# A change to a kernel

A Trainium2 kernel in Tile. Each change is traced through the code before it is run; then its result is given, and at the end why.

## The inputs

From the reference program:

~~~python
D_MODEL = 1024
BATCH = 1
SEQ = 1024
DEPTH = 1
N_META = 16
CHUNK = 128
Q_BLOCK = 128
PAD = CHUNK - N_META
D_SSD = 2 * D_MODEL
SSD_HEAD_DIM = 64
H_SSD = D_SSD // SSD_HEAD_DIM
SSD_GROUPS = 4
D_STATE = 128
CONV_K = 4
CONV_DIM = D_SSD + 2 * SSD_GROUPS * D_STATE
H_ATT = 16
ATT_HEAD_DIM = 64
D_ATT = H_ATT * ATT_HEAD_DIM
N_COLS = D_SSD + CONV_DIM + H_SSD + D_ATT + 3 * D_ATT + H_ATT + 2 * D_MODEL
EPS = 1e-6
PLE_DIM = 256
HEAD_DIM = 64
DIFF_HEADS = 4
DIFF_QK = 2 * HEAD_DIM
DIFF_V = 2 * HEAD_DIM
DIFF_WIDTH = DIFF_HEADS * DIFF_V
DIL_HEADS = 8
DIL_WIDTH = DIL_HEADS * HEAD_DIM
DIL_PATTERNS = ((128, 1), (512, 4), (2048, 16))
MIX_WIDTH = DIFF_WIDTH + DIL_WIDTH
NORM_EPS = 1e-6
MASK_VALUE = -1e30
IN_SPLIT_SIZES = (
    DIFF_HEADS * DIFF_QK,
    DIFF_HEADS * DIFF_QK,
    DIFF_WIDTH,
    DIL_WIDTH,
    DIL_WIDTH,
    DIL_WIDTH,
    MIX_WIDTH,
)
IN_WIDTH = sum(IN_SPLIT_SIZES)
_drawn_inputs = setup_inputs
def setup_inputs(seed=0):
    out = dict(first_inputs(seed))
    for name, value in second_inputs(seed + 1).items():
        if name != "x":
            out[name + "_2"] = value
    return out
def setup_inputs(seed=0):
    import zlib
    import numpy as np
    out = dict(_drawn_inputs(seed))
    spreads = {}
    factors = {'mix_norm_g_2': 6.635,
     'diff_q_norm_g_2': 8.0,
     'diff_k_norm_g_2': 8.0,
     'lambda_q1_2': 6.07,
     'lambda_k1_2': 4.399,
     'lambda_k2_2': 3.909,
     'diff_sub_norm_g_2': 8.0,
     'dil_q_norm_g_2': 8.0,
     'dil_k_norm_g_2': 8.0,
     'ple_norm_g_2': 8.0}
    for name, (base, spread) in spreads.items():
        noise = np.random.default_rng([zlib.crc32(name.encode()), seed]).standard_normal(out[name].shape)
        drawn = base * np.exp(spread * noise) if base else spread * noise
        out[name] = __import__('jax').numpy.asarray(drawn.astype(out[name].dtype))
    for name, factor in factors.items():
        out[name] = (out[name] * factor).astype(out[name].dtype)
    return out
~~~

## The kernel

This version passes the check below. Parts that the changes do not touch are left out, as marked.

~~~python
from contextlib import ExitStack
import numpy as np
import concourse.bass as bass
import concourse.tile as tile
from concourse import mybir
from concourse._compat import with_exitstack
F32 = mybir.dt.float32
F32R = mybir.dt.float32r
BF16 = mybir.dt.bfloat16
AF = mybir.ActivationFunctionType
ALU = mybir.AluOpType
AX = mybir.AxisListType
T = 1024
META = 16
L = T + META
D = 1024
KD = D // 128
SLOT = 1044
EPS = 1e-6
BIG = 1e30
HUGE = 3e38
DIFF_SLOPES = [2.0 ** (-2 * (h + 1)) for h in range(4)]
DIL_SLOPES = [2.0 ** (-(h + 1)) for h in range(8)]
LAM_INIT = 0.2
PIECES_L = [(0, 348), (348, 696), (696, 1040)]
PIECES_T = [(16, 528), (528, 1040)]
MARK = lambda name: None
PARAM_COLS = {}
def _param_layout():
    off = 0
    for name, n in (("norm_pre", 8), ("mix", 8), ("ple", 8), ("conv_w", 96), ("conv_b", 24),
                    ("d_skip", 16), ("ssd_norm", 16), ("gate_bias", 16), ("dqg", 1), ("dkg", 1),
                    ("bqg", 1), ("bkg", 1), ("sub", 1), ("b48", 1), ("sgn", 1)):
        PARAM_COLS[name] = (off, off + n)
        off += n
    return off
NPARAM = _param_layout()
ROW_POST = (0, 1024)
ROW_ALOG = (1024, 1056)
ROW_LAM = (1056, 1312)
NROW = 1312
class Kern:
    def __init__(self, ctx, tc, t, out):
        self.tc, self.nc, self.t, self.out = tc, tc.nc, t, out
        self.big = ctx.enter_context(tc.tile_pool(name="big", bufs=41))
        self.cst = ctx.enter_context(tc.tile_pool(name="cst", bufs=1))
        self.sm = ctx.enter_context(tc.tile_pool(name="sm", bufs=2))
        self.dr = ctx.enter_context(tc.tile_pool(name="dr", bufs=1, space=bass.MemoryType.DRAM))
        self.ps = ctx.enter_context(tc.tile_pool(name="ps", bufs=1, space=bass.MemoryType.PSUM))
        self.n = 0
    def slot(self, name, dt=F32, w=SLOT):
        self.n += 1
        return self.big.tile([128, w], dt, tag="big", name=f"{name}_{self.n}")
    def bank(self):
        return self.ps.tile([128, 512], F32, tag="bank", name="bank", bufs=8)
    def pslot(self, name):
        a, b = PARAM_COLS[name]
        return self.params[:, a:b]
    def mm3(self, ps, lh, ll, rh, rl, start, stop):
        te = self.nc.tensor
        te.matmul(ps, lh, rh, start=start, stop=False)
        te.matmul(ps, lh, rl, start=False, stop=False)
        te.matmul(ps, ll, rh, start=False, stop=stop)
    def split_sb(self, src, hi, lo):
        self.nc.scalar.activation(out=hi, in_=src, func=AF.Copy)
        self.nc.gpsimd.tensor_tensor(out=lo, in0=src, in1=hi.bitcast(F32), op=ALU.subtract)
    def split_ps(self, src, hi, lo, scale=1.0):
        nc = self.nc
        nc.scalar.activation(out=hi, in_=src, func=AF.Copy, scale=scale)
        if scale == 1.0:
            nc.vector.tensor_tensor(out=lo, in0=src, in1=hi.bitcast(F32), op=ALU.subtract)
        else:
            nc.vector.scalar_tensor_tensor(out=lo, in0=src, scalar=scale, in1=hi.bitcast(F32),
                                           op0=ALU.mult, op1=ALU.subtract)
    def plan(self, strips):
        self.wq = strips
        self.wi = 0
        self.wraw = {}
        self.wsp = {}
    def _wload(self, i):
        if i < len(self.wq) and i not in self.wraw and i not in self.wsp:
            key, ap = self.wq[i]
            w = ap.shape[1] * ap.shape[2]
            raw = self.slot("wraw", w=w)
            self.nc.sync.dma_start(out=raw, in_=ap.rearrange("p k c -> p (k c)"))
            self.wraw[i] = raw
    def _wsplit(self, i):
        if i < len(self.wq) and i not in self.wsp:
            self._wload(i)
            raw = self.wraw.pop(i)
            w = raw.shape[1]
            hi = self.slot("whi", F32R, w)
            lo = self.slot("wlo", F32R, w)
            self.split_sb(raw, hi, lo)
            self.wsp[i] = (hi, lo)
    def strip(self, key):
        i = self.wi
        assert self.wq[i][0] == key, (self.wq[i][0], key)
        self.wi += 1
        self._wsplit(i)
        self._wload(i + 1)
        self._wsplit(i + 1)
        self._wload(i + 2)
        hi, lo = self.wsp.pop(i)
        c = self.wq[i][1].shape[2]
        return (hi.rearrange("p (k c) -> p k c", c=c), lo.rearrange("p (k c) -> p k c", c=c))
    def project(self, key, act, pieces, consume, m=128, late=None):
        wh, wl = self.strip(key)
        nk = wh.shape[1]
        for n, (c0, c1) in enumerate(pieces):
            if n and late:
                late()
            ps = self.bank()
            for k in range(nk):
                uh, ul = act(k, c0, c1)
                self.mm3(ps[:m, :c1 - c0], wh[:, k, :m], wl[:, k, :m], uh, ul, k == 0, k == nk - 1)
            consume(ps[:m, :c1 - c0], c0, c1)
            yield 3 * nk * (c1 - c0) / 2.4
    def consts(self):
        nc, t = self.nc, self.t
        cm = self.cst.tile([128, 5, 128], F32, name="cm")
        nc.sync.dma_start(out=cm, in_=t["cm"])
        self.ident, self.U, self.Ls, self.blk, fm = (cm[:, i, :] for i in range(5))
        self.identb = self.cst.tile([128, 128], BF16, name="identb")
        self.maskb = self.cst.tile([128, 128], BF16, name="maskb")
        nc.vector.tensor_copy(out=self.identb, in_=self.ident)
        nc.vector.tensor_copy(out=self.maskb, in_=fm)
        self.ones = self.cst.tile([128, 128], F32, name="ones")
        nc.vector.memset(self.ones, 1.0)
        self.params = self.cst.tile([128, NPARAM], F32, name="params")
        nc.sync.dma_start(out=self.params, in_=t["params"])
        self.alog = self.cst.tile([128, 32], F32, name="alog")
        nc.sync.dma_start(out=self.alog, in_=t["rows"][ROW_ALOG[0]:ROW_ALOG[1]].partition_broadcast(128))
        self.eps = self.cst.tile([128, 1], F32, name="eps")
        nc.vector.memset(self.eps, EPS)
        a, b = PARAM_COLS["conv_w"]
        self.cwh = self.cst.tile([128, 120], F32, name="cwh")
        nc.vector.tensor_scalar(out=self.cwh, in0=self.params[:, a:a + 120], scalar1=0.5, scalar2=None,
                                op0=ALU.mult)
        self.gbh = self.cst.tile([128, 16], F32, name="gbh")
        nc.vector.tensor_scalar(out=self.gbh, in0=self.pslot("gate_bias"), scalar1=0.5, scalar2=None, op0=ALU.mult)
        self.sb48 = self.cst.tile([48, 1], F32, name="sb48")
        nc.vector.tensor_tensor(out=self.sb48, in0=self.pslot("b48")[:48], in1=self.pslot("sgn")[:48],
                                op=ALU.mult)
    def rstd(self, out, ss, n):
        self.nc.scalar.activation(out=out, in_=ss, func=AF.Sqrt, scale=1.0 / n, bias=self.eps[:ss.shape[0]])
        self.nc.vector.reciprocal(out=out, in_=out)
    def u1(self, k, c0, c1):
        return self.uh[k][:, c0:c1], self.ul[k][:, c0:c1]
    def u2(self, k, c0, c1):
        return halves(self.u2t, k, c0, c1)
    def normed_T(self, tiles, gain, act, col0):
        nc = self.nc
        for k in range(KD):
            ps = self.bank()
            w = 0
            for x in tiles:
                r = x.shape[0]
                nc.tensor.transpose(ps[:, w:w + r], x[:, k * 128:(k + 1) * 128], self.ident[:r, :r])
                w += r
            h, l = act(k, col0, col0 + w)
            nc.scalar.activation(out=h, in_=ps[:, :w], func=AF.Copy, scale=gain[:, k:k + 1])
            nc.vector.scalar_tensor_tensor(out=l, in0=ps[:, :w], scalar=gain[:, k:k + 1],
                                           in1=h.bitcast(F32), op0=ALU.mult, op1=ALU.subtract)
    def prologue(self):
# ... lines 166 to 170 left out
        ss = self.cst.tile([128, 9], F32, name="ss0")
# ... lines 172 to 190 left out
    def dt_f(self):
# ... lines 192 to 194 left out
        def consume(ps, c0, c1):
            nc.scalar.activation(out=raw[:48, c0:c1], in_=ps, func=AF.Identity, scale=sgn[:48], bias=self.sb48)
        yield from self.project("w48", self.u1, PIECES_L, consume, m=48)
        ps = self.bank()
# ... lines 199 to 201 left out
        x = cst.tile([128, 9, 48], F32, name="dtx")
# ... lines 203 to 209 left out
        V = nc.vector
        V.tensor_scalar(out=z, in0=e, scalar1=2.0, scalar2=None, op0=ALU.add)
        V.reciprocal(out=z, in_=z)
        V.tensor_tensor(out=z, in0=z, in1=e, op=ALU.mult)
        V.tensor_tensor(out=e, in0=z, in1=z, op=ALU.mult)
        V.tensor_scalar(out=q, in0=e, scalar1=1.0 / 17, scalar2=None, op0=ALU.mult)
        for n in (15, 13, 11, 9, 7, 5, 3):
            V.scalar_tensor_tensor(out=q, in0=q, scalar=1.0 / n, in1=e, op0=ALU.add, op1=ALU.mult)
        V.scalar_tensor_tensor(out=q, in0=q, scalar=1.0, in1=z, op0=ALU.add, op1=ALU.mult)
        V.tensor_scalar(out=x, in0=x, scalar1=0.0, scalar2=None, op0=ALU.max)
        sp = x
        V.scalar_tensor_tensor(out=sp, in0=q, scalar=2.0, in1=x, op0=ALU.mult, op1=ALU.add)
        self.sp = sp
        yield 2000
        ps = self.bank()
        te = nc.tensor
# ... lines 226 to 230 left out
        V.tensor_copy(out=tot[:, 1:, :], in_=ps[:, 128:256].rearrange("p (b h) -> p b h", h=16))
        V.tensor_copy(out=tot[:, 0, :], in_=ps[:, 272:288])
# ... lines 233 to 235 left out
        V.tensor_tensor(out=csp[:, 1:, :], in0=tot[:, :8, :], in1=ps[:, 0:128].rearrange("p (b h) -> p b h", h=16),
                        op=ALU.add)
        V.tensor_copy(out=csp[:16, 0, :], in_=ps[:16, 256:272])
# ... lines 239 to 248 left out
        self.d_csp = self.dr.tile([16, L], F32, name="d_csp")
        nc.sync.dma_start(out=self.d_csp, in_=row[:16, :L])
        yield 2000
        ea = cst.tile([128, 32], F32, name="ea")
        nc.scalar.activation(out=ea, in_=self.alog, func=AF.Exp)
        adt = self.slot("adt", w=288).rearrange("p (b c) -> p b c", c=32)
        V.scalar_tensor_tensor(out=adt, in0=sp[:, :, 0:32], scalar=-1.0,
                               in1=ea.unsqueeze(1).to_broadcast([128, 9, 32]), op0=ALU.mult, op1=ALU.mult)
        ps = self.bank()
        te.matmul(ps[:, 0:256], self.U, adt[:, 1:9, :])
        te.matmul(ps[:, 256:512], self.Ls, adt[:, 1:9, :])
        self.acs = cst.tile([128, 8, 32], F32, name="acs")
        V.tensor_copy(out=self.acs, in_=ps[:, 0:256].rearrange("p (c h) -> p c h", h=32))
        dec = cst.tile([128, 9, 32], F32, name="dec")
        nc.scalar.activation(out=dec[:, 1:, :], in_=ps[:, 256:512].rearrange("p (c h) -> p c h", h=32), func=AF.Exp)
        ps = self.bank()
        te.matmul(ps[:16, 0:32], self.Ls[:16, :16], adt[:16, 0, :])
        nc.scalar.activation(out=dec[:16, 0, :], in_=ps[:16, 0:32], func=AF.Exp)
        self.dec = dec
        arow = self.slot("arow")
# ... lines 269 to 273 left out
        self.d_acs = self.dr.tile([8, 32, 128], F32, name="d_acs")
# ... lines 275 to 278 left out
    def blkcols(b):
        return (0, 16) if b == 0 else (16 + 128 * (b - 1), 128)
    def stack_q(self, src, stacks, c0, c1, scale):
        nc = self.nc
        for j, st in enumerate(stacks):
            a, b = (0, 64) if j == 0 else (64, 128)
            hi = st[0][a:b, c0:c1]
            nc.scalar.activation(out=hi, in_=src[a:b], func=AF.Copy, scale=scale)
            nc.vector.scalar_tensor_tensor(out=st[1][a:b, c0:c1], in0=src[a:b], scalar=scale,
                                           in1=hi.bitcast(F32), op0=ALU.mult, op1=ALU.subtract)
    def move_q(self, stacks, n):
        for j, st in enumerate(stacks):
            a, b = ((0, 64), (64, 128))[j]
            o, p = ((64, 128), (0, 64))[j]
            self.nc.sync.dma_start(out=st[0][o:p, :n].bitcast(F32), in_=st[1][a:b, :n].bitcast(F32))
    def move_k(self, stacks, n):
        for j, st in enumerate(stacks):
            a, b = ((0, 64), (64, 128))[j]
            o, p = ((64, 128), (0, 64))[j]
            self.nc.sync.dma_start(out=st[0][o:p, :n].bitcast(F32), in_=st[1][a:b, :n].bitcast(F32))
            self.nc.sync.dma_start(out=st[1][o:p, :n].bitcast(F32), in_=st[0][a:b, :n].bitcast(F32))
    def v_tokens(self, vT, blocks):
# ... lines 301 to 304 left out
        real = [b for b in blocks if b[1] == 128]
        for g in range(0, len(real), 4):
            ps = self.bank()
            for n, (c0, w) in enumerate(real[g:g + 4]):
                nc.tensor.transpose(ps[:, n * 128:(n + 1) * 128], vT[:, c0:c0 + 128], self.ident)
            nc.scalar.activation(out=v[:, g * 128:g * 128 + 512], in_=ps, func=AF.Copy)
        if len(real) < len(blocks):
            vm = self.sm.tile([16, 128], F32, tag="vm", name="vm", bufs=2)
# ... lines 313 to 316 left out
    def fox_project(self, p, st):
        nc = self.nc
        k = [(self.slot("kx", F32R), self.slot("ky", F32R)) for _ in range(2)]
        yield from self.project(("k", p), self.u1, PIECES_L,
                                lambda ps, c0, c1: self.stack_q(ps, k, c0, c1, 1.0))
        self.move_k(k, L)
        st["k"] = k
        q = [(self.slot("qs", F32R), self.slot("qt", F32R)) for _ in range(2)]
        yield from self.project(("q", p), self.u1, PIECES_T,
                                lambda ps, c0, c1: self.stack_q(ps, q, c0 - 16, c1 - 16, -0.125))
        self.move_q(q, T)
        st["q"] = [s[0] for s in q]
        del q
        vT = self.slot("vT")
        yield from self.project(("v", p), self.u1, PIECES_L,
                                lambda ps, c0, c1: nc.scalar.activation(out=vT[:, c0:c1], in_=ps, func=AF.Copy))
        st["vT"] = vT
    def fox_gate(self, p, st):
        zs = self.slot("zs", w=T)
        st["zs"] = zs
        yield from self.project(("za", p), self.u1, PIECES_T,
                                lambda ps, c0, c1: self.silu2(ps, zs[:, c0 - 16:c1 - 16]))
    def silu2(self, ps, out):
        nc = self.nc
        nc.scalar.activation(out=out, in_=ps, func=AF.Tanh, scale=0.5)
        nc.vector.scalar_tensor_tensor(out=out, in0=out, scalar=1.0, in1=ps, op0=ALU.add, op1=ALU.mult)
    @staticmethod
    def pipeline(n, A, B, C):
        yield A(0)
        for i in range(n):
            if i + 1 < n:
                yield A(i + 1)
            if i + 1 == n:
                yield None
            if i:
                yield C(i - 1)
            yield B(i)
        yield C(n - 1)
    def fox_attend(self, p, st):
        nc, te = self.nc, self.nc.tensor
        cb = []
        for j in range(2):
            c = self.ph.tile([128, L], F32, tag="cb", name="cb", bufs=2)
            nc.sync.dma_start(out=c, in_=self.d_csp[2 * p + j].partition_broadcast(128))
            cb.append(c)
        st["v"], st["vm"] = self.v_tokens(st.pop("vT"), [self.blkcols(b) for b in range(9)])
        y = self.slot("y", w=T)
        Ns, PTs, O = {}, {}, [None]
        def A(i):
            W = 16 + 128 * (i + 1)
            npc = -(-W // 512)
            w = -(-W // npc)
            w += w % 2
            Ns[i] = []
            for j in range(2):
                N = self.slot("N")
                mn = self.sm.tile([128, 3], F32, tag="mn", name="mn", bufs=4)
                qt = st["q"][j][:, i * 128:(i + 1) * 128]
                for c in range(npc):
                    s0, s1 = c * w, min(W, c * w + w)
                    S = self.bank()
                    S = S[:, :s1 - s0]
                    last = c == npc - 1
                    te.matmul(S, qt, st["k"][j][0][:, s0:s1], start=True, stop=False)
                    te.matmul(S, qt, st["k"][j][1][:, s0:s1], start=False, stop=not last)
                    if last:
                        te.matmul(S[:, s1 - s0 - 128:], self.identb, self.maskb, start=False, stop=True)
                    nc.vector.tensor_tensor_reduce(
                        out=N[:, s0:s1], in0=cb[j][:, s0:s1], in1=S, scale=1.0,
                        scalar=mn[:, c - 1:c] if c else HUGE, op0=ALU.add, op1=ALU.min, accum_out=mn[:, c:c + 1])
                nc.scalar.activation(out=N[:, :W], in_=N[:, :W], func=AF.Exp, scale=-1.0, bias=mn[:, npc - 1:npc],
                                     accum_out=self.lall[:, 2 * p + j, i:i + 1])
                Ns[i].append(N)
            return 4 * max(W, 512) / 2.4
        def B(i):
            PTs[i] = []
            for j in range(2):
                pt = self.slot("pt", w=1024)
                pm = self.sm.tile([16, 128], F32, tag="pm", name="pm", bufs=4)
                N = Ns[i][j]
                ps = self.bank()
                te.transpose(ps[:16, :128], N[:, 0:16], self.ident)
                nc.vector.tensor_copy(out=pm, in_=ps[:16, :128])
                self.transposes(N, 16, i + 1, pt)
                PTs[i].append((pt, pm))
            del Ns[i]
            return 2 * (i + 2) * 109
        def C(i):
            if i % 4 == 0:
                O[0] = self.bank()
            for b in range(i + 2):
                for j in range(2):
                    pt, pm = PTs[i][j]
                    o = O[0][64 * j:64 * j + 64, (i % 4) * 128:(i % 4 + 1) * 128]
                    c = slice(64 * j, 64 * j + 64)
                    if b == 0:
                        te.matmul(o, st["vm"][:, c], pm, start=True, stop=False)
                    else:
                        te.matmul(o, st["v"][:, b - 1, c], pt[:, (b - 1) * 128:b * 128], start=False, stop=b == i + 1)
            del PTs[i]
            if i % 4 == 3:
                c = slice((i - 3) * 128, (i + 1) * 128)
                nc.vector.scalar_tensor_tensor(out=y[:, c], in0=O[0], scalar=0.5, in1=st["zs"][:, c], op0=ALU.mult,
                                               op1=ALU.mult)
            return (i + 2) * 110
        yield from self.pipeline(8, A, B, C)
        nc.sync.dma_start(out=self.d_yatt[p], in_=y)
    def transposes(self, N, off, nb, pt):
        nc = self.nc
        for g in range(0, nb, 4):
            n = min(4, nb - g)
            ps = self.bank()
            for b in range(n):
                c = off + (g + b) * 128
                nc.tensor.transpose(ps[:, b * 128:(b + 1) * 128], N[:, c:c + 128], self.ident)
            self.evac(pt[:, g * 128:(g + n) * 128], ps[:, :n * 128])
    def evac(self, out, ps):
        self.ev = getattr(self, "ev", 0) + 1
        if self.ev % 2:
            self.nc.scalar.activation(out=out, in_=ps, func=AF.Copy)
        else:
            self.nc.vector.tensor_copy(out=out, in_=ps)
    def conv_strip(self, j):
        nc, V = self.nc, self.nc.vector
        raw = self.slot("raw")
        nc.vector.memset(raw[:, 0:3], 0.0)
        yield from self.project(("xbc", j), self.u1, PIECES_L,
                                lambda ps, c0, c1: nc.scalar.activation(out=raw[:, 3 + c0:3 + c1], in_=ps, func=AF.Copy))
        acc = self.slot("acc")
        w = lambda k: self.cwh[:, k * 24 + j:k * 24 + j + 1]
        nc.scalar.activation(out=acc[:, :L], in_=raw[:, 3:3 + L], func=AF.Identity, scale=w(3),
                             bias=self.cwh[:, 96 + j:97 + j])
        for k in (0, 1, 2):
            V.scalar_tensor_tensor(out=acc[:, :L], in0=raw[:, k:k + L], scalar=w(k), in1=acc[:, :L], op0=ALU.mult,
                                   op1=ALU.add)
        nc.scalar.activation(out=raw[:, :L], in_=acc[:, :L], func=AF.Tanh)
        V.scalar_tensor_tensor(out=acc[:, :L], in0=raw[:, :L], scalar=1.0, in1=acc[:, :L], op0=ALU.add, op1=ALU.mult)
        return acc
    def ssd_project(self, g, st):
        st["B"] = yield from self.conv_strip(16 + g)
        st["C"] = yield from self.conv_strip(20 + g)
        st["x"] = []
        for q in range(4):
            a = yield from self.conv_strip(4 * g + q)
            st["x"].append(a)
    def ssd_chunks(self, g, st):
        nc, te, V, G = self.nc, self.nc.tensor, self.nc.vector, self.nc.gpsimd
        hs = slice(8 * g, 8 * g + 8)
        y = [self.slot("yq", w=T) for _ in range(4)]
        st["y"] = y
        h = None
        def hview(a):
            return a.rearrange("p (h d) -> p h d", d=64)
        def tokens(c, c0, w):
# ... lines 471 to 473 left out
            xdt = self.ph.tile([128, 512], F32, tag="xdt", name="xdt", bufs=2)
            V.tensor_tensor(out=hview(xdt[:w]), in0=hview(ps[:w]),
                            in1=self.sp[:w, c, hs].unsqueeze(2).to_broadcast([w, 8, 64]), op=ALU.mult)
            if c == 8:
                return xdt, None, None
            pb = self.bank()
            te.transpose(pb[:w, :128], st["B"][:, c0:c0 + w], self.ident)
            bt = self.sm.tile([128, 128], F32, tag="bt", name="bt", bufs=2)
            nc.scalar.activation(out=bt[:w], in_=pb[:w, :128], func=AF.Copy)
            xdd = self.ph.tile([128, 512], F32, tag="xdd", name="xdd", bufs=2)
            G.tensor_tensor(out=hview(xdd[:w]), in0=hview(xdt[:w]),
                            in1=self.dec[:w, c, hs].unsqueeze(2).to_broadcast([w, 8, 64]), op=ALU.mult)
            return xdt, xdd, bt
        def state(bt, xdd, w):
            ps = self.bank()
            te.matmul(ps, bt[:w], xdd[:w])
            return ps
        r8 = lambda a: a.rearrange("p (h l) -> p h l", l=128)
        def prep(c):
            c0 = 16 + 128 * c
            cols = slice(c0, c0 + 128)
            ab = self.slot("ab", w=1024)
            nc.sync.dma_start(out=ab, in_=self.d_acs[c, hs].rearrange("h l -> (h l)").partition_broadcast(128))
# ... lines 497 to 499 left out
            cbm = self.sm.tile([128, 128], F32, tag="cbm", name="cbm", bufs=2)
            V.tensor_tensor(out=cbm, in0=self.U, in1=ps[:, :128], op=ALU.mult)
            E = self.slot("E", w=1024)
            nc.scalar.activation(out=E, in_=ab, func=AF.Exp)
            for k in range(8):
                V.tensor_scalar(out=ab[:, k * 128:(k + 1) * 128], in0=ab[:, k * 128:(k + 1) * 128],
                                scalar1=self.acs[:, c, 8 * g + k:8 * g + k + 1], scalar2=0.0, op0=ALU.subtract,
                                op1=ALU.min)
            nc.scalar.activation(out=ab, in_=ab, func=AF.Exp)
            V.tensor_tensor(out=r8(ab), in0=r8(ab), in1=cbm.unsqueeze(1).to_broadcast([128, 8, 128]), op=ALU.mult)
            ce = self.ph.tile([128, 1024], F32, tag="cb", name="ce", bufs=2)
            G.tensor_tensor(out=r8(ce), in0=r8(E), in1=st["C"][:, cols].unsqueeze(1).to_broadcast([128, 8, 128]),
                            op=ALU.mult)
            return ab, E, ce, xdt, xdd, bt
# ... lines 514 to 516 left out
        ps = state(bt, xdd, 16)
        h = self.ph.tile([128, 512], F32, tag="h", name="h", bufs=2)
        nc.scalar.activation(out=h, in_=ps, func=AF.Copy)
        yield 1000
        for c in range(8):
            cols = slice(16 + 128 * c, 144 + 128 * c)
            ab, E, ce, xdt, xdd, bt = nx
            if c < 7:
# ... lines 525 to 527 left out
            for k in range(0, 8, 2):
                for w, x, first in ((xdt, ab, True), (h, ce, False)):
                    for e in range(2):
                        te.matmul(yp[64 * e:64 * e + 64, k * 64:k * 64 + 128], w[:, (k + e) * 64:(k + e + 1) * 64],
                                  x[:, (k + e) * 128:(k + e + 1) * 128], start=first, stop=not first)
            for q in range(4):
                V.scalar_tensor_tensor(out=y[q][:, c * 128:(c + 1) * 128], in0=st["x"][q][:, cols],
                                       scalar=self.pslot("d_skip")[:, 4 * g + q:4 * g + q + 1],
                                       in1=yp[:, q * 128:(q + 1) * 128], op0=ALU.mult, op1=ALU.add)
            if c < 7:
                ps = state(bt, xdd, 128)
                hn = self.ph.tile([128, 512], F32, tag="h", name="h", bufs=2)
                G.tensor_tensor(out=hview(hn), in0=hview(h), in1=r8(E)[:, :, 127:128].to_broadcast([128, 8, 64]),
                                op=ALU.mult)
                V.tensor_tensor(out=hn, in0=hn, in1=ps, op=ALU.add)
                h = hn
            yield 1800
    def ssd_z(self, g, st):
        st["zs"] = []
        for q in range(4):
            zs = self.slot("zq", w=T)
            st["zs"].append(zs)
            yield from self.project(("zs", 4 * g + q), self.u1, PIECES_T,
                                    lambda ps, c0, c1: self.silu2(ps, zs[:, c0 - 16:c1 - 16]))
    def ssd_gate(self, g, st):
        nc, V, G = self.nc, self.nc.vector, self.nc.gpsimd
        acc = None
        for q in range(4):
# ... lines 556 to 558 left out
            if q:
                G.tensor_tensor(out=acc, in0=acc, in1=zs, op=ALU.add)
            else:
                acc = zs
            nc.sync.dma_start(out=self.d_yssd[4 * g + q], in_=y)
        st["acc"] = acc
    def ssd_ssq(self, g, st):
        nc = self.nc
        acc = st.pop("acc")
        row = self.slot("ssrow", w=T)
        for hf in range(2):
            ps = self.bank()
            nc.tensor.matmul(ps[:1, :], self.ones[:, 0:1], acc[:, hf * 512:(hf + 1) * 512])
            nc.scalar.activation(out=row[:1, hf * 512:(hf + 1) * 512], in_=ps[:1, :], func=AF.Sqrt, scale=1.0 / 512,
                                 bias=self.eps[:1])
        nc.vector.reciprocal(out=row[:1], in_=row[:1, :T])
        nc.sync.dma_start(out=self.d_rs[g:g + 1], in_=row[:1])
    def inv_rows(self, n, dst):
        nc = self.nc
        l = self.lall[:, :n, :].rearrange("p h i -> p (h i)")
        nc.vector.reciprocal(out=l, in_=l)
        ps = self.bank()
        nc.tensor.transpose(ps[:8 * n, :128], l, self.ident)
        lr = self.sm.tile([128, 128], F32, tag="lr", name="lr", bufs=1)
        nc.scalar.activation(out=lr[:8 * n], in_=ps[:8 * n, :128], func=AF.Copy)
        nc.sync.dma_start(out=dst.rearrange("h (i t) -> (h i) t", t=128), in_=lr[:8 * n])
    def gates(self, ms):
        nc = self.nc
        for m in ms:
            gt = self.slot("gt", w=T)
            yield from self.project(
                ("g", m), self.u1, PIECES_T,
                lambda ps, c0, c1: nc.scalar.activation(out=gt[:, c0 - 16:c1 - 16], in_=ps, func=AF.Tanh, scale=0.5,
                                                        bias=self.gbh[:, m:m + 1]))
            nc.sync.dma_start(out=self.d_gate[m], in_=gt)
    def load_y(self, g):
        nc, V = self.nc, self.nc.vector
        norm = self.pslot("ssd_norm")
        out = []
        for k in range(4):
            raw = self.slot("yl", w=T)
            if g >= 2:
# ... lines 601 to 605 left out
                V.scalar_tensor_tensor(out=raw, in0=raw, scalar=norm[:, k:k + 1], in1=rb, op0=ALU.mult, op1=ALU.mult)
            else:
                p = 4 * g + k
                rb = self.slot("rb", w=T)
# ... lines 610 to 617 left out
    def merge_out(self, ys):
        nc, V, G, t = self.nc, self.nc.vector, self.nc.gpsimd, self.t
        A = [self.slot("A", w=T) for _ in range(8)]
        mg = [[None] * 8 for _ in range(2)]
        for g in range(6):
            nx = None
            gen = self.load_y(g + 1) if g < 5 else iter(())
            for m in range(8):
                if m % 2 == 0:
                    nx = next(gen, nx)
                if g == 5 and m == 4:
                    wo = self.load_wide(t["w_out"], 0)
                gt = self.slot("gt", w=T)
                nc.sync.dma_start(out=gt, in_=self.d_gate[m + (8 if g < 2 else 0)])
                wh, wl = self.strip(("proj", g, m))
                for hf in range(2):
                    c = slice(512 * hf, 512 * hf + 512)
                    a = A[m][:, c]
                    ps = self.bank()
                    for k in range(4):
                        self.mm3(ps, wh[:, k, :], wl[:, k, :], ys[k][0][:, c], ys[k][1][:, c], k == 0, k == 3)
                    dst = a if g == 0 else gt[:, c]
                    V.scalar_tensor_tensor(out=dst, in0=gt[:, c], scalar=1.0, in1=ps, op0=ALU.add, op1=ALU.mult)
                    if g:
                        G.tensor_tensor(out=a, in0=a, in1=dst, op=ALU.add)
                    if g == 5:
                        s = self.slot("mg", F32R, 1024)
                        nc.scalar.activation(out=s[:, :512], in_=a, func=AF.Copy, scale=0.5)
                        V.scalar_tensor_tensor(out=s[:, 512:], in0=a, scalar=0.5, in1=s[:, :512].bitcast(F32),
                                               op0=ALU.mult, op1=ALU.subtract)
                        mg[hf][m] = s
            ys = nx
        del A, nx, gt, a, s, dst
        MARK("w_out")
        post = self.slot("post", w=D)
        nc.sync.dma_start(out=post, in_=t["rows"][ROW_POST[0]:ROW_POST[1]].partition_broadcast(128))
        self.u2t = [None, None]
        proj = [[None] * 4 for _ in range(2)]
        def finish(hf):
            self.u2t[hf] = [self.slot("u2", F32R, 1024) for _ in range(KD)]
            self.normed_T(proj[hf], self.pslot("mix"), self.u2, hf * 512)
            proj[hf] = None
        for hf, i, ch, ps in self.wide_product(t["w_out"], mg, wo):
# ... lines 661 to 674 left out
            ss = self.sm.tile([128, 2], F32, tag="ss", name="ss", bufs=4)
            nc.scalar.activation(out=j, in_=pr, func=AF.Square, accum_out=ss[:, 0:1])
            self.rstd(ss[:, 0:1], ss[:, 0:1], D)
            V.scalar_tensor_tensor(out=pr, in0=pr, scalar=ss[:, 0:1], in1=post, op0=ALU.mult, op1=ALU.mult)
            G.tensor_tensor(out=x, in0=x, in1=pr, op=ALU.add)
            nc.sync.dma_start(out=self.d_x1[n], in_=x)
            nc.scalar.activation(out=j, in_=x, func=AF.Square, accum_out=ss[:, 1:2])
            self.rstd(ss[:, 1:2], ss[:, 1:2], D)
            V.tensor_scalar(out=pr, in0=x, scalar1=ss[:, 1:2], scalar2=None, op0=ALU.mult)
        return lambda: finish(1)
    def wide_product(self, w, act, wo):
        nx = None
        for hf, ch in ((0, 0), (0, 1), (1, 1), (1, 0)):
            if nx is not None:
                wo, nx = nx, None
            for i in range(4):
# ... lines 691 to 693 left out
                for k in range(8):
                    h, l = halves(act, k, hf * 512 + i * 128, hf * 512 + i * 128 + 128)
                    self.mm3(ps, h, l, wo[k][0], wo[k][1], k == 0, k == 7)
                yield hf, i, ch, ps
    def load_wide(self, w, ch):
        out = []
        for k in range(w.shape[0] // 128):
            raw = self.slot("wl", w=512)
            self.nc.sync.dma_start(out=raw, in_=w[k * 128:(k + 1) * 128, ch * 512:(ch + 1) * 512])
            s = self.slot("wo", F32R, 1024)
            self.split_sb(raw, s[:, :512], s[:, 512:])
            out.append((s[:, :512], s[:, 512:]))
        return out
    def qk_strip(self, key, gain, scale, stacks, late=None):
        nc, V = self.nc, self.nc.vector
        raw = self.slot("qraw", w=T)
        r = self.slot("qr", w=T)
        def consume(ps, c0, c1):
            nc.scalar.activation(out=raw[:, c0:c1], in_=ps, func=AF.Copy)
            nc.scalar.activation(out=r[:, c0:c1], in_=ps, func=AF.Square)
        yield from self.project(key, self.u2, [(0, 512), (512, 1024)], consume, late=late)
        for c0 in (0, 512):
            c = slice(c0, c0 + 512)
            ps = self.bank()
            nc.tensor.matmul(ps, self.blk, r[:, c])
            nc.scalar.activation(out=r[:, c], in_=ps, func=AF.Sqrt, scale=1.0, bias=self.eps)
        V.reciprocal(out=r, in_=r)
        V.scalar_tensor_tensor(out=raw, in0=raw, scalar=gain, in1=r, op0=ALU.mult, op1=ALU.mult)
        self.stack_q(raw, stacks, 0, T, scale)
        yield 1700
    def pair_project(self, kind, p, st, late=None):
        nc = self.nc
        d = kind == "d"
        g = (self.pslot("dqg"), self.pslot("dkg")) if d else (self.pslot("bqg"), self.pslot("bkg"))
        k = [(self.slot("kx", F32R), self.slot("ky", F32R)) for _ in range(2)]
        yield from self.qk_strip((kind + "k", p), g[1], 1.0, k, late)
        self.move_k(k, T)
        st["k"] = k
        q = [(self.slot("qs", F32R), self.slot("qt", F32R)) for _ in range(2)]
        sc = -0.125 / DIFF_SLOPES[p] if d else -0.125
        yield from self.qk_strip((kind + "q", p), g[0], sc, q)
        self.move_q(q, T)
        st["q"] = [s[0] for s in q]
        del q
        vT = self.slot("vT")
        yield from self.project((kind + "v", p), self.u2, [(0, 512), (512, 1024)],
                                lambda ps, c0, c1: nc.scalar.activation(out=vT[:, c0:c1], in_=ps, func=AF.Copy))
        st["vT"] = vT
    def scores(self, st, j, i, bias, scale, lsum):
        nc, te = self.nc, self.nc.tensor
        N = self.slot("N", w=T)
        mn = self.sm.tile([128, 3], F32, tag="mn", name="mn", bufs=4)
        o = 896 - 128 * i
        for c in range(2):
            S = self.bank()
            cs = slice(c * 512, (c + 1) * 512)
            for v in range(2):
                te.matmul(S, st["q"][j][:, i * 128:(i + 1) * 128], st["k"][j][v][:, cs], start=v == 0, stop=v == 1)
            nc.vector.tensor_tensor_reduce(
                out=N[:, cs], in0=bias[:, o + c * 512:o + (c + 1) * 512], in1=S, scale=scale,
                scalar=mn[:, 0:1] if c else HUGE, op0=ALU.add, op1=ALU.min, accum_out=mn[:, c:c + 1])
        nc.scalar.activation(out=N, in_=N, func=AF.Exp, scale=-1.0, bias=mn[:, 1:2], accum_out=lsum)
        return N
    def diff_attend(self, p, st):
        nc, te, V = self.nc, self.nc.tensor, self.nc.vector
        y = self.slot("yd", w=T)
        Ws, PTs, O = {}, {}, [None]
        st["v"], _ = self.v_tokens(st.pop("vT"), [(128 * b, 128) for b in range(8)])
        def A(i):
            l = self.sm.tile([128, 4], F32, tag="ld", name="ld", bufs=3)
            l0 = self.lall[:, p, i:i + 1]
            P = [self.scores(st, j, i, self.dist, DIFF_SLOPES[p], l[:, 1:2] if j else l0) for j in range(2)]
            Ws[i] = (P, l, l0)
            return 8 * 216
        def B(i):
            P, l, l0 = Ws.pop(i)
            V.reciprocal(out=l[:, 1:2], in_=l[:, 1:2])
            V.scalar_tensor_tensor(out=l[:, 1:2], in0=l[:, 1:2], scalar=self.nlam, in1=l0, op0=ALU.mult, op1=ALU.mult)
            V.scalar_tensor_tensor(out=P[0], in0=P[1], scalar=l[:, 1:2], in1=P[0], op0=ALU.mult, op1=ALU.add)
            pt = self.slot("pt", w=1024)
            self.transposes(P[0], 0, 8, pt)
            PTs[i] = pt
            return 8 * 109
        def C(i):
            pt = PTs.pop(i)
            if i % 4 == 0:
                O[0] = self.bank()
            for b in range(8):
                te.matmul(O[0][:, (i % 4) * 128:(i % 4 + 1) * 128], st["v"][:, b, :], pt[:, b * 128:(b + 1) * 128],
                          start=b == 0, stop=b == 7)
            if i % 4 == 3:
                nc.scalar.activation(out=y[:, (i - 3) * 128:(i + 1) * 128], in_=O[0], func=AF.Copy)
            return 8 * 218
        yield from self.pipeline(8, A, B, C)
        nc.sync.dma_start(out=self.d_y2[p], in_=y)
    def dil_attend(self, p, st):
        nc, te = self.nc, self.nc.tensor
        bias = []
        for j in range(2):
            b = self.ph.tile([128, 1920], F32, tag="tab", name="tab", bufs=3)
            nc.sync.dma_start(out=b, in_=self.t["tab"][2 * p + j])
            bias.append(b)
        y = self.slot("yb", w=T)
        Ns, PTs, O = {}, {}, [None]
        st["v"], _ = self.v_tokens(st.pop("vT"), [(128 * b, 128) for b in range(8)])
        def A(i):
            Ns[i] = [self.scores(st, j, i, bias[j], 1.0, self.lall[:, 4 + 2 * p + j, i:i + 1]) for j in range(2)]
            return 8 * 216
        def B(i):
            PTs[i] = []
            for j in range(2):
                pt = self.slot("pt", w=1024)
                self.transposes(Ns[i][j], 0, 8, pt)
                PTs[i].append(pt)
            del Ns[i]
            return 16 * 109
        def C(i):
            if i % 4 == 0:
                O[0] = self.bank()
            for b in range(8):
                for j in range(2):
                    te.matmul(O[0][64 * j:64 * j + 64, (i % 4) * 128:(i % 4 + 1) * 128],
                              st["v"][:, b, 64 * j:64 * j + 64], PTs[i][j][:, b * 128:(b + 1) * 128],
                              start=b == 0, stop=b == 7)
            del PTs[i]
            if i % 4 == 3:
                nc.scalar.activation(out=y[:, (i - 3) * 128:(i + 1) * 128], in_=O[0], func=AF.Copy)
            return 8 * 110
        yield from self.pipeline(8, A, B, C)
        nc.sync.dma_start(out=self.d_y2[4 + p], in_=y)
    def lam_value(self):
        nc, V = self.nc, self.nc.vector
        lv = self.cst.tile([128, 256], F32, name="lv")
        nc.sync.dma_start(out=lv, in_=self.t["rows"][ROW_LAM[0]:ROW_LAM[1]].partition_broadcast(128))
        pr = self.cst.tile([128, 2, 64], F32, name="lpr")
        v = lv.rearrange("p (a b c) -> p a b c", a=2, b=2)
        V.tensor_tensor(out=pr, in0=v[:, :, 0, :], in1=v[:, :, 1, :], op=ALU.mult)
        s = self.cst.tile([128, 2], F32, name="lsm")
        V.tensor_reduce(out=s, in_=pr, op=ALU.add, axis=AX.X)
        nc.scalar.activation(out=s, in_=s, func=AF.Exp)
        self.lam = self.cst.tile([128, 1], F32, name="lam")
        V.tensor_tensor(out=self.lam, in0=s[:, 0:1], in1=s[:, 1:2], op=ALU.subtract)
        self.nlam = self.cst.tile([128, 1], F32, name="nlam")
        V.tensor_scalar(out=self.nlam, in0=self.lam, scalar1=LAM_INIT, scalar2=-1.0, op0=ALU.add, op1=ALU.mult)
        self.subg = self.cst.tile([128, 1], F32, name="subg")
        V.tensor_scalar(out=self.subg, in0=self.pslot("sub"), scalar1=0.5 * (1.0 - LAM_INIT), scalar2=None,
                        op0=ALU.mult)
    def tail(self):
        nc, te, V, G, t = self.nc, self.nc.tensor, self.nc.vector, self.nc.gpsimd, self.t
        yt = [[None] * 8 for _ in range(2)]
        pre = {}
        def load(k):
# ... lines 846 to 848 left out
            if k < 4:
                nc.sync.dma_start(out=rb, in_=self.d_rl2[k].partition_broadcast(128))
                V.tensor_tensor(out=y, in0=y, in1=rb, op=ALU.mult)
                nc.scalar.activation(out=rb, in_=y, func=AF.Square)
            else:
                for j in range(2):
                    nc.sync.dma_start(out=rb[64 * j:64 * j + 64],
# ... lines 856 to 858 left out
        def subnorm(k):
            y, rb = pre[k]
            for c in (slice(0, 512), slice(512, 1024)):
                ps = self.bank()
                te.matmul(ps, self.ones, rb[:, c])
                nc.scalar.activation(out=rb[:, c], in_=ps, func=AF.Sqrt, scale=1.0 / 128, bias=self.eps)
            V.reciprocal(out=rb, in_=rb)
            V.scalar_tensor_tensor(out=y, in0=y, scalar=self.subg, in1=rb, op0=ALU.mult, op1=ALU.mult)
        zt = {}
        def combine(k):
            y, _ = pre.pop(k)
            zs = zt.pop(k)
            V.tensor_tensor(out=zs, in0=zs, in1=y, op=ALU.mult)
            for h in range(2):
                s = self.slot("yt", F32R, 1024)
                self.split_sb(zs[:, h * 512:(h + 1) * 512], s[:, :512], s[:, 512:])
                yt[h][k] = s
        def zproj(k):
            zs = zt[k] = self.slot("zs2", w=T)
            run(self.project(("z", k), self.u2, [(0, 512), (512, 1024)],
                             lambda ps, c0, c1: self.silu2(ps, zs[:, c0:c1])))
        zproj(4)
        self.inv_rows(12, self.d_rl2)
# ... lines 882 to 914 left out
        def finish(hf):
            u3[hf] = [self.slot("u3", F32R, 1024) for _ in range(KD)]
            self.normed_T(raw[hf], self.pslot("ple"), lambda k, a, b: halves(u3, k, a, b), hf * 512)
            raw[hf] = None
        for hf, i, ch, ps in self.wide_product(t["w_out_2"], yt, wo):
# ... lines 920 to 929 left out
            if ch != hf:
# ... lines 931 to 933 left out
                ss = self.sm.tile([128, 2], F32, tag="ss", name="ss", bufs=4)
# ... lines 935 to 939 left out
        def load_p(hf):
            ph[hf] = []
            for k in range(2):
                r = self.slot("pT", w=512)
                nc.sync.dma_start(out=r, in_=t["pT"][k][:, hf * 512:hf * 512 + 512])
                s = self.slot("ph", F32R, 1024)
                self.split_sb(r, s[:, :512], s[:, 512:])
                ph[hf].append(s)
        wp = {}
        for hf, i, ch, ps in self.wide_product(t["w_gate"], u3, wg):
# ... lines 950 to 970 left out
    def build(self, dbg=None, stop=None):
        nc, t = self.nc, self.t
        S = []
# ... lines 974 to 992 left out
        self.d_yatt = self.dr.tile([8, 128, T], F32, name="d_yatt")
        self.d_yssd = self.dr.tile([16, 128, T], F32, name="d_yssd")
        self.d_y2 = self.dr.tile([8, 128, T], F32, name="d_y2")
        self.d_gate = self.dr.tile([16, 128, T], F32, name="d_gate")
        self.d_rs = self.dr.tile([4, T], F32, name="d_rs")
        self.d_rl = self.dr.tile([16, T], F32, name="d_rl")
        self.d_rl2 = self.dr.tile([12, T], F32, name="d_rl2")
        self.d_x1 = self.dr.tile([8, 128, D], F32, name="d_x1")
        self.lall = self.cst.tile([128, 16, 8], F32, name="lall")
        phx = ExitStack()
        self.ph = phx.enter_context(self.tc.tile_pool(name="ph1", bufs=1))
# ... lines 1004 to 1007 left out
        st = {}
# ... lines 1009 to 1052 left out
        self.ph = phx.enter_context(self.tc.tile_pool(name="ph3", bufs=1))
        self.dist = self.ph.tile([128, 1920], F32, tag="tab", name="dist", bufs=3)
# ... lines 1055 to 1072 left out
def halves(t, k, c0, c1):
    h = c0 // 512
    a, b = c0 - 512 * h, c1 - 512 * h
    return t[h][k][:, a:b], t[h][k][:, 512 + a:512 + b]
def run(g):
    for _ in g:
        pass
def merge(a, b, ratio, stop=False):
    ta = tb = 0.0
    da = db = held = False
# ... lines 1083 to 1097 left out
_SHAPES = [("x", (T, D)), ("meta_tokens", (META, D)), ("cm", (128, 5, 128)), ("params", (128, NPARAM)),
# ... lines 1099 to 1103 left out
def kernel_body(ctx: ExitStack, tc: tile.TileContext, t, out):
    with tc.manual_schedule():
        Kern(ctx, tc, t, out).build()
def _strips(w):
    k, n = w.shape
    return np.ascontiguousarray(w.reshape(k // 128, 128, n // 128, 128).transpose(2, 1, 0, 3))
def _cols(v):
    return v.reshape(-1, 128).T
# ... lines 1112 to 1153 left out
def kernel(**inputs):
# ... lines 1155 to 1159 left out
    data = layout(inputs)
    arrays, args = {}, {}
    for name, shape in _SHAPES:
# ... lines 1163 to 1165 left out
        args[name] = nc.dram_tensor(f"in_{name}_dram", v.shape, _mybir.dt.from_np(v.dtype), kind="ExternalInput").ap()
    out = nc.dram_tensor("out_0_dram", (1, T, D), F32, kind="ExternalOutput").ap()
# ... lines 1168 to 1172 left out
~~~

## The check

Each version is built for the chip and then run in the instruction-level simulator with its race detector on. The run must end, and the outputs must be finite and agree with the reference within bounds. A version can fail by a data race, a semaphore race, a deadlock, NaN or inf, wrong values, a read of memory that it has not written, or a refusal by the build. The simulator fills memory that was never written with NaN and refuses most reads of bytes that still belong to an earlier tile. Tile gives a tile its slot at its first write; tiles of one tag take their slots in the order in which the code first writes them, while other ready work may be reordered; a deadlock over slots is found when the kernel is built.

## Change 1, to the kernel above

~~~diff
--- before.py
+++ after.py
@@ -52,7 +52,9 @@
         self.n += 1
         return self.big.tile([128, w], dt, tag="big", name=f"{name}_{self.n}")
     def bank(self):
-        return self.ps.tile([128, 512], F32, tag="bank", name="bank", bufs=8)
+        return self.ps.tile([128, 512], F32, tag="bank", name="bank", bufs=4)
+    def bank2(self):
+        return self.ps.tile([128, 2, 512], F32, tag="bank2", name="bank2", bufs=2)
     def pslot(self, name):
         a, b = PARAM_COLS[name]
         return self.params[:, a:b]
@@ -364,27 +366,29 @@
         Ns, PTs, O = {}, {}, [None]
         def A(i):
             W = 16 + 128 * (i + 1)
-            npc = -(-W // 512)
-            w = -(-W // npc)
-            w += w % 2
+            n = -(-W // 512)
+            w = W // n + (W // n) % 2
             Ns[i] = []
             for j in range(2):
                 N = self.slot("N")
-                mn = self.sm.tile([128, 3], F32, tag="mn", name="mn", bufs=4)
+                mn = self.sm.tile([128, 2], F32, tag="mn", name="mn", bufs=4)
                 qt = st["q"][j][:, i * 128:(i + 1) * 128]
-                for c in range(npc):
-                    s0, s1 = c * w, min(W, c * w + w)
-                    S = self.bank()
-                    S = S[:, :s1 - s0]
-                    last = c == npc - 1
-                    te.matmul(S, qt, st["k"][j][0][:, s0:s1], start=True, stop=False)
-                    te.matmul(S, qt, st["k"][j][1][:, s0:s1], start=False, stop=not last)
-                    if last:
-                        te.matmul(S[:, s1 - s0 - 128:], self.identb, self.maskb, start=False, stop=True)
+                for g, pcs in enumerate(((0, 1), (2,)) if n == 3 else (range(n),)):
+                    S = self.bank2() if len(pcs) == 2 else self.bank().unsqueeze(1)
+                    for x, c in enumerate(pcs):
+                        s0, s1 = c * w, min(W, c * w + w)
+                        o = S[:, x, :s1 - s0]
+                        last = c == n - 1
+                        te.matmul(o, qt, st["k"][j][0][:, s0:s1], start=True, stop=False)
+                        te.matmul(o, qt, st["k"][j][1][:, s0:s1], start=False, stop=not last)
+                        if last:
+                            te.matmul(o[:, s1 - s0 - 128:], self.identb, self.maskb, start=False, stop=True)
+                    s0, m = pcs[0] * w, len(pcs)
+                    v = lambda a: a[:, s0:s1].rearrange("p (a b) -> p a b", a=m)
                     nc.vector.tensor_tensor_reduce(
-                        out=N[:, s0:s1], in0=cb[j][:, s0:s1], in1=S, scale=1.0,
-                        scalar=mn[:, c - 1:c] if c else HUGE, op0=ALU.add, op1=ALU.min, accum_out=mn[:, c:c + 1])
-                nc.scalar.activation(out=N[:, :W], in_=N[:, :W], func=AF.Exp, scale=-1.0, bias=mn[:, npc - 1:npc],
+                        out=v(N), in0=v(cb[j]), in1=S[:, :, :(s1 - s0) // m], scale=1.0,
+                        scalar=mn[:, 0:1] if g else HUGE, op0=ALU.add, op1=ALU.min, accum_out=mn[:, g:g + 1])
+                nc.scalar.activation(out=N[:, :W], in_=N[:, :W], func=AF.Exp, scale=-1.0, bias=mn[:, g:g + 1],
                                      accum_out=self.lall[:, 2 * p + j, i:i + 1])
                 Ns[i].append(N)
             return 4 * max(W, 512) / 2.4
@@ -421,7 +425,7 @@
             return (i + 2) * 110
         yield from self.pipeline(8, A, B, C)
         nc.sync.dma_start(out=self.d_yatt[p], in_=y)
-    def transposes(self, N, off, nb, pt):
+    def transposes(self, N, off, nb, pt, act=False):
         nc = self.nc
         for g in range(0, nb, 4):
             n = min(4, nb - g)
@@ -429,10 +433,10 @@
             for b in range(n):
                 c = off + (g + b) * 128
                 nc.tensor.transpose(ps[:, b * 128:(b + 1) * 128], N[:, c:c + 128], self.ident)
-            self.evac(pt[:, g * 128:(g + n) * 128], ps[:, :n * 128])
-    def evac(self, out, ps):
+            self.evac(pt[:, g * 128:(g + n) * 128], ps[:, :n * 128], act)
+    def evac(self, out, ps, act=False):
         self.ev = getattr(self, "ev", 0) + 1
-        if self.ev % 2:
+        if act or self.ev % 2:
             self.nc.scalar.activation(out=out, in_=ps, func=AF.Copy)
         else:
             self.nc.vector.tensor_copy(out=out, in_=ps)
@@ -639,7 +643,7 @@
                     dst = a if g == 0 else gt[:, c]
                     V.scalar_tensor_tensor(out=dst, in0=gt[:, c], scalar=1.0, in1=ps, op0=ALU.add, op1=ALU.mult)
                     if g:
-                        G.tensor_tensor(out=a, in0=a, in1=dst, op=ALU.add)
+                        V.tensor_tensor(out=a, in0=a, in1=dst, op=ALU.add)
                     if g == 5:
                         s = self.slot("mg", F32R, 1024)
                         nc.scalar.activation(out=s[:, :512], in_=a, func=AF.Copy, scale=0.5)
@@ -742,17 +746,17 @@
     def scores(self, st, j, i, bias, scale, lsum):
         nc, te = self.nc, self.nc.tensor
         N = self.slot("N", w=T)
-        mn = self.sm.tile([128, 3], F32, tag="mn", name="mn", bufs=4)
+        mn = self.sm.tile([128, 2], F32, tag="mn", name="mn", bufs=4)
         o = 896 - 128 * i
+        S = self.bank2()
         for c in range(2):
-            S = self.bank()
-            cs = slice(c * 512, (c + 1) * 512)
             for v in range(2):
-                te.matmul(S, st["q"][j][:, i * 128:(i + 1) * 128], st["k"][j][v][:, cs], start=v == 0, stop=v == 1)
-            nc.vector.tensor_tensor_reduce(
-                out=N[:, cs], in0=bias[:, o + c * 512:o + (c + 1) * 512], in1=S, scale=scale,
-                scalar=mn[:, 0:1] if c else HUGE, op0=ALU.add, op1=ALU.min, accum_out=mn[:, c:c + 1])
-        nc.scalar.activation(out=N, in_=N, func=AF.Exp, scale=-1.0, bias=mn[:, 1:2], accum_out=lsum)
+                te.matmul(S[:, c, :], st["q"][j][:, i * 128:(i + 1) * 128], st["k"][j][v][:, c * 512:(c + 1) * 512],
+                          start=v == 0, stop=v == 1)
+        nc.vector.tensor_tensor_reduce(
+            out=N, in0=bias[:, o:o + 1024], in1=S.rearrange("p a b -> p (a b)"), scale=scale, scalar=HUGE,
+            op0=ALU.add, op1=ALU.min, accum_out=mn[:, 0:1])
+        nc.scalar.activation(out=N, in_=N, func=AF.Exp, scale=-1.0, bias=mn[:, 0:1], accum_out=lsum)
         return N
     def diff_attend(self, p, st):
         nc, te, V = self.nc, self.nc.tensor, self.nc.vector
@@ -771,7 +775,7 @@
             V.scalar_tensor_tensor(out=l[:, 1:2], in0=l[:, 1:2], scalar=self.nlam, in1=l0, op0=ALU.mult, op1=ALU.mult)
             V.scalar_tensor_tensor(out=P[0], in0=P[1], scalar=l[:, 1:2], in1=P[0], op0=ALU.mult, op1=ALU.add)
             pt = self.slot("pt", w=1024)
-            self.transposes(P[0], 0, 8, pt)
+            self.transposes(P[0], 0, 8, pt, act=True)
             PTs[i] = pt
             return 8 * 109
         def C(i):
~~~

### Trace

1. The diff, hunk by hunk.
 - `bank()`: tag "bank" drops from 8 to 4 buffers of one 2 KiB bank; new `bank2()`: tag "bank2", [128, 2, 512] F32, 2 buffers of two banks.
 - `fox_attend.A`: piece width `w` is computed anew; pieces 0 and 1 share a `bank2` tile when there are two or three pieces; `mn` shrinks to 2 columns; one reduce covers a group.
 - `transposes`/`evac`: new `act` flag.
 - `merge_out`: the add into `a` moves from GpSimd to Vector.
 - `scores`: one `bank2` tile, one reduce over 1024 columns, `mn` of 2 columns.
 - `diff_attend.B`: passes `act=True`.

2. PSUM space. Per partition: 4 × 2 KiB + 2 × 4 KiB = 16 KiB, and the Trainium skill gives PSUM 8 banks of 2 KiB. The sum fits exactly if "bank" and "bank2" are the only tags; every printed PSUM tile comes from `bank()` or `bank2()`, and the pool has no other printed user.

3. Piece widths in `A`. For i = 0..7, W = 144, 272, 400, 528, 656, 784, 912, 1040.
 - W = 144, 272, 400: n = 1, w = W, even. One piece 0..W.
 - W = 528: n = 2, 528 // 2 = 264, even; pieces 0..264, 264..528.
 - 656: 328; 784: 392; 912: 456. All even, all exactly W/2.
 - 1040: n = 3, 1040 // 3 = 346, even, so w = 346. Pieces c = 0: 0..346; c = 1: 346..692; c = 2: `min(W, c * w + w)` = min(1040, 1038) = 1038. So the last piece ends at 1038, not 1040.
 The old code used the ceiling: -(-1040 // 3) = 347, then `w += w % 2` gives 348, pieces 0..348, 348..696, 696..1040. The new code takes the floor, 346, and 3 × 346 = 1038. Columns 1038 and 1039 are not covered by any matmul or reduce.

4. Is the floor of 1040/3 right? 3 × 346 = 1038 and 1040 − 1038 = 2, so 1040 // 3 = 346 with remainder 2. `(W // n) % 2` is 346 % 2 = 0, hence no rounding up. The gap stands.

5. What happens to columns 1038..1039 at i = 7? `N = self.slot("N")` is a fresh tile of tag "big", 1044 wide. The reduce writes `v(N)` over 0..692 for g = 0 and 692..1038 for g = 1. Then `nc.scalar.activation(out=N[:, :W], in_=N[:, :W], ...)` reads 0..1040. No printed line of `A` writes N columns 1038 and 1039 before this read. The tile occupies a slot used before by other tiles of tag "big" (41 buffers, many uses), so those 8 bytes per partition belong to an earlier tile or were never written. The activation reads them.

6. Could an earlier write under the name N cover them? `self.slot` builds a new tile on each call, and `Ns[i].append(N)` follows the activation. No memset precedes. The read is of bytes the tile has not written, on every j and every p, since `pipeline(8, A, B, C)` always calls `A(7)`. The check refuses reads of bytes belonging to an earlier tile; if the slot had never been written there, it is a read of memory that it has not written. Slots of "big" are reused heavily: each projection takes `wraw`, `whi`, `wlo` tiles, and 1024-wide strips and tiles never touch columns 1038..1039, but either state is memory this tile has not written.

7. The mask in that same piece. The last piece has s1 − s0 = 346, and the mask goes to `o[:, s1 - s0 - 128:]`, that is columns 218..346 of `o`, global 910..1038. The diagonal block is 912..1040. So the mask is shifted by two columns as well, which would make wrong values even if the read were allowed. That comes after the read in effect.

8. The group rearrange. For g = 0 in the case n = 3: `s0, m = pcs[0] * w, len(pcs)` = 0, 2 and s1 stays from c = 1, 692. `v(a)` gives [128, 2, 346]; `S[:, :, :346]` matches. For g = 1: s0 = 692, s1 = 1038, m = 1, [128, 1, 346], and `self.bank().unsqueeze(1)` gives [128, 1, 512]; shapes agree. For n = 2, s1 = 2w = W, m = 2, equal halves. `v` is called inside its own iteration, so late binding does no harm. After the loop `g` is 1 for n = 3 and 0 otherwise; the bias `mn[:, g:g + 1]` is the last minimum, chained through `scalar=mn[:, 0:1] if g else HUGE`.

9. Matmul outputs in a two-bank tile. `S[:, x, :s1 - s0]` starts at x × 2048 bytes and has at most 512 columns, so each output stays inside one bank, as the Trainium skill requires of a matmul output. Accumulation groups are one per bank, so one start's clearing over its zero region does not touch the other. The Vector reduce takes one PSUM tensor (`in1`) and `cb` from SBUF; the limit of one PSUM tensor input is kept.

10. `scores`: `bias[:, o:o + 1024]` with o = 896 − 128i runs 896..1920 at i = 0 and 0..1024 at i = 7, inside 1920. `N` is w = T, written in full by one reduce. `S.rearrange("p a b -> p (a b)")` is 1024 contiguous fp32. Nothing open here.

11. Slots with 4 single banks. `fox_attend.C` keeps `O[0]` over four calls; `ssd_chunks` keeps `yp` (left out) within a chunk. `B` takes one bank at a time after. Whether merged generators hold several at once depends on `build` and `merge`, partly left out; the printed holders, one `O[0]` plus short-lived projection and transpose banks, leave a bank to turn over. No cycle is seen in printed lines.

12. `merge_out` add on Vector: `a` and `dst` are SBUF F32 tiles, legal for Vector; Tile places the semaphores for the write of `dst` before the read. `act=True` moves a PSUM copy to Scalar, which may read PSUM. `evac` still counts `ev`; harmless.

13. Weighing. The certain fault is at i = 7 in `A`: floor division makes w = 346, the pieces end at 1038, and the activation reads N[:, 1038:1040] unwritten. It happens on every schedule. The misplaced mask would give wrong values but the run is expected to stop at the read first. The forecast is a refused read of memory that this tile has not written.

Verdict before the run: it reads memory that it has not written, or goes out of bounds (chance of passing: 3 in 100).

### Result

The version read memory that it had not written, or went out of bounds.

~~~text
RuntimeError: Attempt to read data for sbuf tensor N_101_1164 (id: 151) accessed memory that's partially uninitialized
~~~

## Trying a fix

Step 3 found this fault: the floor in `w = W // n + (W // n) % 2` stops the pieces at 1038. The message's sbuf tensor N_101_1164 (id 151), "partially uninitialized", fits the read of columns 1038 and 1039 in step 5. The width has to round up.

~~~diff
--- before.py
+++ after.py
@@ -368,5 +368,6 @@
             W = 16 + 128 * (i + 1)
             n = -(-W // 512)
-            w = W // n + (W // n) % 2
+            w = -(-W // n)
+            w += w % 2
             Ns[i] = []
             for j in range(2):
~~~

At W = 1040 the width is 348: the groups cover 0..696 and 696..1040, so the Exp reads only written columns of `N`. The last piece is 344 wide, and its mask lands on 912..1040. Other widths stay the same. No tile is added, so the PSUM total stays 16 KiB and the slot order that already built is unchanged. What remains is a fault hidden behind the read, such as a wrong value or race in the two-bank reduces. Chance of passing: 90 in 100.

The patched version passed the check.

The run confirms that the ceiling cures the read: the pass, in the simulator and not on a chip, shows that the remaining two-bank tiles and grouped reduces hide no fault that this check finds. The patch replaces one line and gives up nothing of the change. The moved add, `act=True` and the new `scores` passed only together with the rest; no run tested them alone.

## Why change 1 failed

In most reads, such as this activation's, every byte that the read of a tile covers must first have been written in that tile. `min(W, c * w + w)` only cuts the last piece short when the pieces overshoot W; it cannot stretch it, so n × w must be at least W. Before the change, `w = -(-W // npc)` rounded up and kept that true.

By the code, a chip would be harmed too (not run): the last two keys would get no score, stale bytes would enter the exponent and the row sum, and the mask would sit at 910..1038.

The trace in hindsight. Steps 3 and 5 decided it, and both hold. The result answers step 5's doubt between stale and never-written bytes with "partially uninitialized".

Step 11 rested on left-out lines of `build` and `merge`; the patched version's pass shows that four single banks suffice for this build.

To carry over. When a change rewrites how a width is cut into equal even pieces, compute the last piece's end for every trip, above all where the width is not a multiple of the piece count, and compare it with the range read afterwards.
